# Rotary position embedding over heads, batch 16, sequence 512

A Trainium2 kernel in Tile, and a series of changes to it. Each change is traced through the code, then its result is given.

The kernel moves x through three SBUF tiles of 64 KiB per partition, each holding a pair of slabs in which partition p has 16 consecutive sequence rows, eight per slab. The cos and sin tables are spread to all 128 partitions by matmuls of a 0/±1 matrix `pick` with the bf16 tables, giving one table per slab parity h in `tabs`, with sin negated for the second half. For each pass the scalar engine casts fp32 rows in place to bf16 (`lo`), the vector engine forms the two products and the swapped add in `up`, and the scalar engine expands `up` back to fp32 over the same bytes. Loads and stores go out on the sync queue; `keep_in_program_order` fixes the issue order there and on the scalar engine, and the framework derives the semaphores from the recorded reads and writes. The place of slabs 0 and 1 is stored and reloaded with slabs 6 and 7.

## The reference

~~~python
import numpy as np
def setup_inputs():
    batch, seq, dim = 16, 512, 1024
    num_heads = 16
    return {
        "x": np.random.randn(batch, seq, dim).astype(np.float32),
        "cos": np.random.randn(seq, dim // num_heads // 2).astype(np.float32),
        "sin": np.random.randn(seq, dim // num_heads // 2).astype(np.float32),
        "num_heads": num_heads,
    }
def reference(x: np.ndarray, cos: np.ndarray, sin: np.ndarray, num_heads: int) -> np.ndarray:
    batch, seq, dim = x.shape
    head_dim = dim // num_heads
    half_dim = head_dim // 2
    x = x.reshape(batch, seq, num_heads, head_dim)
    x1, x2 = x[..., :half_dim], x[..., half_dim:]
    cos = cos[None, :, None, :]
    sin = sin[None, :, None, :]
    rotated = np.concatenate([
        x1 * cos - x2 * sin,
        x1 * sin + x2 * cos
    ], axis=-1)
    return rotated.astype(np.float32)
import numpy as _np_drawn
_drawn = setup_inputs
def setup_inputs():
    _np_drawn.random.seed(119921227)
    return _drawn()
~~~

## The kernel

This version passes the check below.

~~~python
import dataclasses
from contextlib import ExitStack
import concourse.bass as bass
import concourse.tile as tile
from concourse import bass_utils, masks, mybir
from concourse._compat import with_exitstack
@with_exitstack
def kernel_body(
    ctx: ExitStack,
    tc: tile.TileContext,
    x: bass.AP,
    cos: bass.AP,
    sin: bass.AP,
    num_heads: int,
    out: bass.AP,
):
    nc = tc.nc
    P = nc.NUM_PARTITIONS
    batch, seq, dim = x.shape
    nh = num_heads
    hd = dim // nh
    half = hd // 2
    bf16 = mybir.dt.bfloat16
    f32 = mybir.dt.float32
    nb = 2
    nslabs = batch // nb
    rpp = nb * seq // P
    W = rpp * dim
    TP = 16
    TS = P // TP
    TW = seq * half // TP
    out_flat = out.rearrange("b s h d -> b s (h d)")
    singles = ctx.enter_context(tc.tile_pool(name="singles", bufs=1))
    pairs = ctx.enter_context(tc.tile_pool(name="pairs", bufs=3))
    psum = ctx.enter_context(tc.tile_pool(
        name="psum", bufs=1, space=bass.MemoryType.PSUM))
    def view(t, offset, *dims):
        return dataclasses.replace(t, offset=t.offset + offset,
                                   ap=[t.ap[0], *[list(d) for d in dims]])
    places = [pairs.tile([P, 2 * W], f32, tag="pair", name="pair") for _ in range(3)]
    def here(s, n=1):
        return view(places[s // 2 % 3], s % 2 * W, (1, n * W))
    def there(t, s, n=1):
        return bass.AP(tensor=t.tensor, offset=t.offset + s // 2 * 2 * P * W + s % 2 * W,
                       ap=[[2 * W, P], [1, n * W]])
    def issue(out, in_):
        tc.keep_in_program_order(nc.sync.dma_start(out=out, in_=in_))
    def load(s, n=1, parts=slice(None)):
        issue(here(s, n)[parts], there(x, s, n)[parts])
    def store(s, n=1, parts=slice(None)):
        issue(there(out_flat, s, n)[parts], here(s, n)[parts])
    EVEN, ODD = slice(0, P, 2), slice(1, P, 2)
    load(0)
    cos_sb = singles.tile([P, TW], f32, tag="cos_sb")
    sin_sb = singles.tile([P, TW], f32, tag="sin_sb")
    for t, src in ((cos_sb, cos), (sin_sb, sin)):
        nc.vector.memset(t, 0.0)
        issue(t[::TS], bass.AP(
            tensor=src.tensor, offset=src.offset, ap=[[TW, TP], [1, TW]]))
    load(1)
    for s in (2, 4):
        for parts in (EVEN, ODD):
            load(s, 2, parts)
    pick = singles.tile([P, 4 * P], bf16, tag="pick")
    nc.gpsimd.memset(pick, 0.0)
    for e in range(2):
        for g in range(2):
            part = view(pick, (2 * e + g) * P + e, (2 * TP, P // (2 * TP)), (2, TP))
            nc.gpsimd.affine_select(
                out=part, in_=part, compare_op=mybir.AluOpType.not_equal,
                fill=1.0 - 2.0 * g, base=0, pattern=[[0, P // (2 * TP)], [-TS, TP]],
                channel_multiplier=1)
    tab1 = singles.tile([P, 2 * TW], bf16, tag="tab1")
    for i, t in enumerate((cos_sb, sin_sb)):
        nc.vector.tensor_copy(out=view(tab1, i * TW, (1, TW)), in_=t)
    accs, tabs = [], []
    for h in range(2):
        acc = psum.tile([P, 2 * rpp * hd], f32, tag=f"acc{h}", name="acc")
        for i in range(2):
            for f in range(2):
                for e in range(2):
                    nc.tensor.matmul(
                        view(acc, i * rpp * hd + f * half, (hd, rpp), (1, half)),
                        view(pick, (2 * e + i * f) * P, (1, P)),
                        view(tab1, i * TW + (2 * e + h) * rpp * half, (half, rpp), (1, half)),
                        start=e == 0, stop=e == 1)
        accs.append(acc)
        tabs.append(singles.tile([P, 2 * rpp * hd], bf16, tag=f"tab{h}", name="tab"))
    nc.vector.tensor_copy(out=tabs[0], in_=accs[0])
    passes = []
    for s in range(nslabs):
        r = 0
        for n in {0: (4, 4), nslabs - 1: (4, 2, 2)}.get(s, (rpp,)):
            passes.append((s, r, n))
            r += n
    def halves(u):
        s, r, n = u
        t = here(s).bitcast(bf16)
        return [view(t, (2 * r + i * n) * dim, (1, n * dim)) for i in range(2)]
    def cast(u):
        s, r, n = u
        copy(halves(u)[0], view(here(s), r * dim, (1, n * dim)))
    def copy(out, in_):
        tc.keep_in_program_order(nc.scalar.copy(out=out, in_=in_))
    for i, u in enumerate(passes):
        s, r, n = u
        if i == 0:
            cast(u)
            cast(passes[1])
            copy(tabs[1], accs[1])
            cast(passes[2])
        elif s > 0:
            for v in passes:
                if v[0] == s + 1:
                    cast(v)
        lo, up = halves(u)
        for t, a in ((up, 0), (lo, rpp * hd)):
            nc.vector.tensor_mul(
                out=t, in0=lo,
                in1=view(tabs[s % 2], a + r * hd, (hd, n), (0, nh), (1, hd)))
        nc.vector.tensor_add(
            out=up, in0=up, in1=view(lo, half, (hd, n * nh), (-half, 2), (1, half)))
        copy(view(here(s), r * dim, (1, n * dim)), up)
        if s == 1:
            for act in (store, load):
                for parts in (EVEN, ODD):
                    act(0 if act is store else 6, 2, parts)
        elif s % 2 and r + n == rpp:
            for parts in (EVEN, ODD) if s == 5 else (slice(None),):
                store(s - 1, 2, parts)
_INS = ['x', 'cos', 'sin', 'num_heads']
_OUTS = [((16, 512, 16, 64), 'float32')]
_NUMBERS = {'num_heads': 16}
def kernel(**inputs):
    import numpy as _np
    import concourse.bacc as _bacc
    import concourse.tile as _tile
    from concourse import mybir as _mybir
    from concourse.bass_utils import run_bass_kernel_spmd as _run
    nc = _bacc.Bacc("TRN2", target_bir_lowering=False, num_devices=1)
    arrays, args = {}, []
    for name in _INS:
        if name in _NUMBERS:
            args.append(_NUMBERS[name])
            continue
        a = _np.ascontiguousarray(inputs[name])
        if a.dtype.kind in "iu":
            a = a.astype(_np.int64)
        arrays[f"in_{name}_dram"] = a
        args.append(nc.dram_tensor(f"in_{name}_dram", a.shape, _mybir.dt.from_np(a.dtype), kind="ExternalInput").ap())
    for i, (shape, dtype) in enumerate(_OUTS):
        dt = _mybir.dt.from_np(_np.dtype(dtype))
        args.append(nc.dram_tensor(f"out_{i}_dram", shape, dt, kind="ExternalOutput").ap())
    with _tile.TileContext(nc) as tc:
        kernel_body(tc, *args)
    r = _run(nc, [arrays], core_ids=[0])
    got = tuple(r.results[0][f"out_{i}_dram"] for i in range(len(_OUTS)))
    return got[0]
~~~

## The check

Each version is built for the chip and then run in the instruction-level simulator with its race detector on. The run must end, and the outputs must be finite and agree with the reference within bounds. A version can fail by a data race (a PSUM bank conflict among them), a semaphore race, a deadlock, NaN or inf, wrong values, a read of memory that it has not written, or a refusal by the build. The simulator fills memory that was never written with NaN and refuses most reads of bytes that still belong to an earlier tile. Tile gives a tile its slot at its first write; tiles of one tag take their slots in the order in which the code first writes them, while other ready work may be reordered; a deadlock over slots is found when the kernel is built.

## Change 1, to the kernel above

~~~diff
--- before.py
+++ after.py
@@ -26,9 +26,9 @@
     nslabs = batch // nb
     rpp = nb * seq // P
     W = rpp * dim
-    TP = 16
+    TP = seq // (2 * rpp)
     TS = P // TP
-    TW = seq * half // TP
+    TW = 2 * rpp * half
     out_flat = out.rearrange("b s h d -> b s (h d)")
     singles = ctx.enter_context(tc.tile_pool(name="singles", bufs=1))
     pairs = ctx.enter_context(tc.tile_pool(name="pairs", bufs=3))
@@ -50,6 +50,13 @@
     def store(s, n=1, parts=slice(None)):
         issue(there(out_flat, s, n)[parts], here(s, n)[parts])
     EVEN, ODD = slice(0, P, 2), slice(1, P, 2)
+    blank = singles.tile([1, 3 * P], f32, tag="blank")
+    nc.vector.memset(view(blank, 0, (1, P)), 0.0)
+    for i, (t, src) in enumerate(((out_flat, None), (cos, 1), (sin, 2))):
+        far = bass.AP(tensor=t.tensor, offset=t.offset, ap=[[P, 1], [1, P]])
+        near = view(blank, i * P, (1, P))
+        tc.keep_in_program_order(nc.scalar.dma_start(
+            out=near if src else far, in_=far if src else near))
     load(0)
     cos_sb = singles.tile([P, TW], f32, tag="cos_sb")
     sin_sb = singles.tile([P, TW], f32, tag="sin_sb")
@@ -59,17 +66,15 @@
             tensor=src.tensor, offset=src.offset, ap=[[TW, TP], [1, TW]]))
     load(1)
     for s in (2, 4):
-        for parts in (EVEN, ODD):
-            load(s, 2, parts)
-    pick = singles.tile([P, 4 * P], bf16, tag="pick")
+        load(s, 2)
+    pick = singles.tile([P, 2 * P], bf16, tag="pick")
     nc.gpsimd.memset(pick, 0.0)
-    for e in range(2):
-        for g in range(2):
-            part = view(pick, (2 * e + g) * P + e, (2 * TP, P // (2 * TP)), (2, TP))
-            nc.gpsimd.affine_select(
-                out=part, in_=part, compare_op=mybir.AluOpType.not_equal,
-                fill=1.0 - 2.0 * g, base=0, pattern=[[0, P // (2 * TP)], [-TS, TP]],
-                channel_multiplier=1)
+    for g in range(2):
+        part = view(pick, g * P, (TP, P // TP), (1, TP))
+        nc.gpsimd.affine_select(
+            out=part, in_=part, compare_op=mybir.AluOpType.not_equal,
+            fill=1.0 - 2.0 * g, base=0, pattern=[[0, P // TP], [-TS, TP]],
+            channel_multiplier=1)
     tab1 = singles.tile([P, 2 * TW], bf16, tag="tab1")
     for i, t in enumerate((cos_sb, sin_sb)):
         nc.vector.tensor_copy(out=view(tab1, i * TW, (1, TW)), in_=t)
@@ -78,19 +83,19 @@
         acc = psum.tile([P, 2 * rpp * hd], f32, tag=f"acc{h}", name="acc")
         for i in range(2):
             for f in range(2):
-                for e in range(2):
-                    nc.tensor.matmul(
-                        view(acc, i * rpp * hd + f * half, (hd, rpp), (1, half)),
-                        view(pick, (2 * e + i * f) * P, (1, P)),
-                        view(tab1, i * TW + (2 * e + h) * rpp * half, (half, rpp), (1, half)),
-                        start=e == 0, stop=e == 1)
+                nc.tensor.matmul(
+                    view(acc, i * rpp * hd + f * half, (hd, rpp), (1, half)),
+                    view(pick, i * f * P, (1, P)),
+                    view(tab1, i * TW + h * rpp * half, (half, rpp), (1, half)),
+                    start=True, stop=True)
         accs.append(acc)
         tabs.append(singles.tile([P, 2 * rpp * hd], bf16, tag=f"tab{h}", name="tab"))
     nc.vector.tensor_copy(out=tabs[0], in_=accs[0])
+    LATE = 4
     passes = []
     for s in range(nslabs):
         r = 0
-        for n in {0: (4, 4), nslabs - 1: (4, 2, 2)}.get(s, (rpp,)):
+        for n in {0: (4, 4), 3: (LATE, rpp - LATE), nslabs - 1: (4, 2, 2)}.get(s, (rpp,)):
             passes.append((s, r, n))
             r += n
     def halves(u):
@@ -111,7 +116,7 @@
             cast(passes[2])
         elif s > 0:
             for v in passes:
-                if v[0] == s + 1:
+                if v[0] == s + 1 and v != (3, 0, LATE):
                     cast(v)
         lo, up = halves(u)
         for t, a in ((up, 0), (lo, rpp * hd)):
@@ -120,14 +125,19 @@
                 in1=view(tabs[s % 2], a + r * hd, (hd, n), (0, nh), (1, hd)))
         nc.vector.tensor_add(
             out=up, in0=up, in1=view(lo, half, (hd, n * nh), (-half, 2), (1, half)))
-        copy(view(here(s), r * dim, (1, n * dim)), up)
+        if s == 1:
+            m = (n - 1) * dim
+            copy(view(here(s), 0, (1, m)), view(up, 0, (1, m)))
+            cast((3, 0, LATE))
+            copy(view(here(s), m, (1, dim)), view(up, m, (1, dim)))
+        else:
+            copy(view(here(s), r * dim, (1, n * dim)), up)
         if s == 1:
             for act in (store, load):
                 for parts in (EVEN, ODD):
                     act(0 if act is store else 6, 2, parts)
         elif s % 2 and r + n == rpp:
-            for parts in (EVEN, ODD) if s == 5 else (slice(None),):
-                store(s - 1, 2, parts)
+            store(s - 1, 2)
 _INS = ['x', 'cos', 'sin', 'num_heads']
 _OUTS = [((16, 512, 16, 64), 'float32')]
 _NUMBERS = {'num_heads': 16}
~~~

The change repacks the tables into TP = 32 blocks with one matmul per quarter, adds small early DMAs through blank, splits slab 3 into two passes, and casts the first of them inside slab 1's split copy-out. Two things are to be checked: whether every pass, those of slabs 3 and 4 included, is cast exactly once, and whether slab 1's first copy-out leaves the rest of up intact.

`LATE` is 4, so `passes` holds (3, 0, 4) and (3, 4, 4) for slab 3. The s == 1 branch calls `cast((3, 0, LATE))`; at s == 2 the test `v != (3, 0, LATE)` leaves only (3, 4, 4). Each pass of slab 3 is cast once.

Slab 3 now runs the loop body twice, and each run enters `elif s > 0:` with s + 1 equal to 4. Each finds (4, 0, 8) and calls `cast(v)`. The first cast lays 8192 bf16 values over the first 16384 bytes of the 32768-byte slab. The second reads those bytes as 4096 fp32 words of two packed bf16 values each, so `lo[j]` becomes roughly x[2j + 1]. Rows 0 to 3 of slab 4 are rotated from wrong data.

Slab 1's first copy-out writes 7 * 1024 fp32 words, bytes 0 to 28672. The unread tail of `up` starts at byte 16384 + 14336 = 30720, so it stays intact. The second cast of slab 4 alone spoils the output.

Verdict: it gives wrong values.

Result: the version gave wrong values.

~~~text
output 0 (16, 512, 16, 64): relative error 3.559e-01 (under 2e-2 is asked for); farthest at (9, 50, 11, 21): 6.5 for -12.372306823730469
~~~

## Change 2, to the kernel above

~~~diff
--- before.py
+++ after.py
@@ -54,13 +54,18 @@
     cos_sb = singles.tile([P, TW], f32, tag="cos_sb")
     sin_sb = singles.tile([P, TW], f32, tag="sin_sb")
     for t, src in ((cos_sb, cos), (sin_sb, sin)):
-        nc.vector.memset(t, 0.0)
-        issue(t[::TS], bass.AP(
-            tensor=src.tensor, offset=src.offset, ap=[[TW, TP], [1, TW]]))
+        tc.keep_in_program_order(nc.scalar.dma_start(out=t[::TS], in_=bass.AP(
+            tensor=src.tensor, offset=src.offset, ap=[[TW, TP], [1, TW]])))
     load(1)
     for s in (2, 4):
         for parts in (EVEN, ODD):
             load(s, 2, parts)
+    i32 = mybir.dt.int32
+    keep = singles.tile([P, 1], i32, tag="keep")
+    nc.gpsimd.iota(keep, pattern=[[0, 1]], base=0, channel_multiplier=1)
+    nc.vector.tensor_single_scalar(keep, keep, TS - 1, op=mybir.AluOpType.bitwise_and)
+    nc.vector.tensor_scalar(keep, keep, 0, -1, op0=mybir.AluOpType.is_equal,
+                            op1=mybir.AluOpType.mult)
     pick = singles.tile([P, 4 * P], bf16, tag="pick")
     nc.gpsimd.memset(pick, 0.0)
     for e in range(2):
@@ -72,6 +77,9 @@
                 channel_multiplier=1)
     tab1 = singles.tile([P, 2 * TW], bf16, tag="tab1")
     for i, t in enumerate((cos_sb, sin_sb)):
+        bits = t.bitcast(i32)
+        nc.vector.tensor_tensor(out=bits, in0=bits, in1=view(keep, 0, (0, TW)),
+                                op=mybir.AluOpType.bitwise_and)
         nc.vector.tensor_copy(out=view(tab1, i * TW, (1, TW)), in_=t)
     accs, tabs = [], []
     for h in range(2):
@@ -126,8 +134,7 @@
                 for parts in (EVEN, ODD):
                     act(0 if act is store else 6, 2, parts)
         elif s % 2 and r + n == rpp:
-            for parts in (EVEN, ODD) if s == 5 else (slice(None),):
-                store(s - 1, 2, parts)
+            store(s - 1, 2)
 _INS = ['x', 'cos', 'sin', 'num_heads']
 _OUTS = [((16, 512, 16, 64), 'float32')]
 _NUMBERS = {'num_heads': 16}
~~~

The change drops the memsets of cos_sb and sin_sb, loads them from the scalar queue, clears the unloaded partitions by a bitwise AND with keep, and merges one store. Two things are to be checked: whether the AND may read the unwritten partitions of cos_sb and sin_sb and leaves them zero, and whether keep is all ones on exactly the partitions that t[::TS] loads.

With `nc.vector.memset(t, 0.0)` gone, the only writer of `cos_sb` ahead of the AND is the scalar-queue DMA into `t[::TS]`. TS is 8, so it fills partitions 0, 8, ..., 120, which is 16 of 128. `bits` spans the whole tile and `in0=bits` reads all 128 partitions, 112 of them never written. The check refuses this read by the AND, whatever the AND does with the value. The loop takes `cos_sb` first, so the run stops there; `sin_sb` has the same hole on the next trip.

`iota` puts p into `keep`. The AND with TS - 1 = 7 leaves p % 8, `is_equal` with 0 gives 1 on multiples of 8, and the factor -1 turns that into an int32 of all ones. Every other partition holds 0, so the mask matches `t[::TS]` exactly. The Trainium skill, in "DVE: scalar operands, raw-bit mode, write accounting and state across instructions", states that AND works exactly on raw bits, so a chip would produce zeros there; only the simulator's rule is broken.

Verdict: it reads memory that it has not written, or goes out of bounds.

Result: the version read memory that it had not written, or went out of bounds.

~~~text
RuntimeError: Attempt to read data for sbuf tensor cos_sb_68 (id: 9) accessed memory that's partially uninitialized
~~~

## Change 3, to the kernel above

~~~diff
--- before.py
+++ after.py
@@ -26,9 +26,8 @@
     nslabs = batch // nb
     rpp = nb * seq // P
     W = rpp * dim
-    TP = 16
-    TS = P // TP
-    TW = seq * half // TP
+    TP = seq // rpp
+    TW = rpp * half
     out_flat = out.rearrange("b s h d -> b s (h d)")
     singles = ctx.enter_context(tc.tile_pool(name="singles", bufs=1))
     pairs = ctx.enter_context(tc.tile_pool(name="pairs", bufs=3))
@@ -51,39 +50,36 @@
         issue(there(out_flat, s, n)[parts], here(s, n)[parts])
     EVEN, ODD = slice(0, P, 2), slice(1, P, 2)
     load(0)
-    cos_sb = singles.tile([P, TW], f32, tag="cos_sb")
-    sin_sb = singles.tile([P, TW], f32, tag="sin_sb")
+    cos_sb = singles.tile([TP, TW], f32, tag="cos_sb")
+    sin_sb = singles.tile([TP, TW], f32, tag="sin_sb")
     for t, src in ((cos_sb, cos), (sin_sb, sin)):
-        nc.vector.memset(t, 0.0)
-        issue(t[::TS], bass.AP(
+        issue(t, bass.AP(
             tensor=src.tensor, offset=src.offset, ap=[[TW, TP], [1, TW]]))
     load(1)
-    for s in (2, 4):
-        for parts in (EVEN, ODD):
-            load(s, 2, parts)
-    pick = singles.tile([P, 4 * P], bf16, tag="pick")
+    load(2, 2)
+    load(4, 2)
+    pick = singles.tile([TP, 4 * P], bf16, tag="pick")
     nc.gpsimd.memset(pick, 0.0)
-    for e in range(2):
+    for h in range(2):
         for g in range(2):
-            part = view(pick, (2 * e + g) * P + e, (2 * TP, P // (2 * TP)), (2, TP))
+            part = view(pick, (2 * h + g) * P, (TP // 2, 2 * P // TP), (1, TP // 2))
             nc.gpsimd.affine_select(
                 out=part, in_=part, compare_op=mybir.AluOpType.not_equal,
-                fill=1.0 - 2.0 * g, base=0, pattern=[[0, P // (2 * TP)], [-TS, TP]],
+                fill=1.0 - 2.0 * g, base=-h, pattern=[[0, 2 * P // TP], [-2, TP // 2]],
                 channel_multiplier=1)
-    tab1 = singles.tile([P, 2 * TW], bf16, tag="tab1")
+    tab1 = singles.tile([TP, 2 * TW], bf16, tag="tab1")
     for i, t in enumerate((cos_sb, sin_sb)):
-        nc.vector.tensor_copy(out=view(tab1, i * TW, (1, TW)), in_=t)
+        nc.gpsimd.tensor_copy(out=view(tab1, i * TW, (1, TW)), in_=t)
     accs, tabs = [], []
     for h in range(2):
         acc = psum.tile([P, 2 * rpp * hd], f32, tag=f"acc{h}", name="acc")
         for i in range(2):
             for f in range(2):
-                for e in range(2):
-                    nc.tensor.matmul(
-                        view(acc, i * rpp * hd + f * half, (hd, rpp), (1, half)),
-                        view(pick, (2 * e + i * f) * P, (1, P)),
-                        view(tab1, i * TW + (2 * e + h) * rpp * half, (half, rpp), (1, half)),
-                        start=e == 0, stop=e == 1)
+                nc.tensor.matmul(
+                    view(acc, i * rpp * hd + f * half, (hd, rpp), (1, half)),
+                    view(pick, (2 * h + i * f) * P, (1, P)),
+                    view(tab1, i * TW, (half, rpp), (1, half)),
+                    start=True, stop=True)
         accs.append(acc)
         tabs.append(singles.tile([P, 2 * rpp * hd], bf16, tag=f"tab{h}", name="tab"))
     nc.vector.tensor_copy(out=tabs[0], in_=accs[0])
~~~

The change packs the tables densely on TP = 64 partitions without memsets, selects rows by h through pick with one matmul each, casts tab1 on gpsimd, and merges loads. Two things are to be checked: whether each pick block for h sends table partition 2 * (p % 32) + h to output partition p with the right sign, and whether every byte of tab1 the matmuls read is written.

TP is 512 / 8 = 64 and TW is 256, so table partition q holds sequence rows 8q to 8q + 7. The block at `(2 * h + g) * P` is walked as columns 32a + k with a < 4 and k < 32. The selected expression is q - 2k - h, so the fill lands at q = 2k + h and column p reads partition 2 * (p % 32) + h. Slab parity h of partition p starts at row 16 * (p % 32) + 8h, which is that partition's first row. The fill is 1 - 2g and the matmul takes g = `i * f`, so only sin for the second half is negated.

The DMA fills all 64 * 256 elements of `cos_sb` and `sin_sb`. The two gpsimd copies then write columns 0 to 255 and 256 to 511 of `tab1`, and each matmul reads one such range on 64 partitions. `pick` is wholly written by its memset.

The f quarters share a bank, each with `start=True`. The Trainium skill ("PSUM — Partial Sum Buffer") states that this clears bits, not data, so the earlier quarter survives.

Verdict: it passes the check.

Result: the version passed the check.

## Change 4, on top of change 3

~~~diff
--- before.py
+++ after.py
@@ -26,8 +26,9 @@
     nslabs = batch // nb
     rpp = nb * seq // P
     W = rpp * dim
-    TP = seq // rpp
-    TW = rpp * half
+    TP = seq // (2 * rpp)
+    TS = P // TP
+    TW = 2 * rpp * half
     out_flat = out.rearrange("b s h d -> b s (h d)")
     singles = ctx.enter_context(tc.tile_pool(name="singles", bufs=1))
     pairs = ctx.enter_context(tc.tile_pool(name="pairs", bufs=3))
@@ -77,12 +78,14 @@
             for f in range(2):
                 nc.tensor.matmul(
                     view(acc, i * rpp * hd + f * half, (hd, rpp), (1, half)),
-                    view(pick, (2 * h + i * f) * P, (1, P)),
-                    view(tab1, i * TW, (half, rpp), (1, half)),
+                    view(pick, i * f * P, (1, P)),
+                    view(tab1, i * TW + h * rpp * half, (half, rpp), (1, half)),
                     start=True, stop=True)
         accs.append(acc)
         tabs.append(singles.tile([P, 2 * rpp * hd], bf16, tag=f"tab{h}", name="tab"))
     nc.vector.tensor_copy(out=tabs[0], in_=accs[0])
+    PART = 3 * dim
+    LAST = {1: dim, 3: dim // 2}
     passes = []
     for s in range(nslabs):
         r = 0
@@ -93,9 +96,14 @@
         s, r, n = u
         t = here(s).bitcast(bf16)
         return [view(t, (2 * r + i * n) * dim, (1, n * dim)) for i in range(2)]
-    def cast(u):
+    def cast(u, a=0, b=None):
         s, r, n = u
-        copy(halves(u)[0], view(here(s), r * dim, (1, n * dim)))
+        m = (n * dim if b is None else b) - a
+        copy(view(halves(u)[0], a, (1, m)), view(here(s), r * dim + a, (1, m)))
+    def copy_out(u, a=0, b=None):
+        s, r, n = u
+        m = (n * dim if b is None else b) - a
+        copy(view(here(s), r * dim + a, (1, m)), view(halves(u)[1], a, (1, m)))
     def copy(out, in_):
         tc.keep_in_program_order(nc.scalar.copy(out=out, in_=in_))
     for i, u in enumerate(passes):
@@ -105,10 +113,10 @@
             cast(passes[1])
             copy(tabs[1], accs[1])
             cast(passes[2])
-        elif s > 0:
+        elif s > 0 and not r:
             for v in passes:
                 if v[0] == s + 1:
-                    cast(v)
+                    cast(v, PART if v[0] == 3 else 0)
         lo, up = halves(u)
         for t, a in ((up, 0), (lo, rpp * hd)):
             nc.vector.tensor_mul(
@@ -116,14 +124,22 @@
                 in1=view(tabs[s % 2], a + r * hd, (hd, n), (0, nh), (1, hd)))
         nc.vector.tensor_add(
             out=up, in0=up, in1=view(lo, half, (hd, n * nh), (-half, 2), (1, half)))
-        copy(view(here(s), r * dim, (1, n * dim)), up)
         if s == 1:
+            copy_out(u, 0, n * dim - LAST[s])
+            cast((3, 0, rpp), 0, PART)
+            copy_out(u, n * dim - LAST[s])
             for act in (store, load):
                 for parts in (EVEN, ODD):
                     act(0 if act is store else 6, 2, parts)
-        elif s % 2 and r + n == rpp:
-            for parts in (EVEN, ODD) if s == 5 else (slice(None),):
-                store(s - 1, 2, parts)
+        elif s == 3:
+            copy_out(u, 0, n * dim - LAST[s])
+        else:
+            copy_out(u)
+        if s == 4:
+            copy_out((3, 0, rpp), rpp * dim - LAST[3])
+            store(2, 2)
+        elif s > 4 and s % 2 and r + n == rpp:
+            store(s - 1, 2)
 _INS = ['x', 'cos', 'sin', 'num_heads']
 _OUTS = [((16, 512, 16, 64), 'float32')]
 _NUMBERS = {'num_heads': 16}
~~~

The change halves TP, doubles TW, moves the h choice from pick to a tab1 offset, and splits the cast of slab 3 and the copy-outs of slabs 1 and 3, delaying store(2, 2). Two things are to be checked: whether the pick columns the matmuls read select table partition p % TP for output p, and whether the split casts and copy_out calls overwrite no element still to be read.

TP is now 32 and TW is 512, so table partition q holds rows 16q to 16q + 15, and output p needs partition p % 32 with the offset `h * rpp * half`. The loop that builds `pick` is unaltered: each block is walked as columns 16a + k with a < 8 and k < 16, filled where q = 2k + h. The matmuls read `view(pick, i * f * P, (1, P))`, the two h = 0 blocks, so output p receives partition 2 * (p % 16). This equals p % 32 only when p % 32 is 0. Output partition 2, for example, gets rows 64 to 79 in place of 32 to 47.

Slab 3's first cast writes bytes 0 to 6144, while its second reads fp32 from byte 12288 on. Slab 1's first copy-out ends at byte 28672, below the unread `up` at 30720. Slab 3's ends at 30720, below 31744, and its tail is copied before `store(2, 2)`. The splits lose nothing, but 31 of every 32 partitions rotate by the wrong angles.

Verdict: it gives wrong values.

Result: the version gave wrong values.

~~~text
output 0 (16, 512, 16, 64): relative error 1.400e+00 (under 2e-2 is asked for); farthest at (12, 42, 5, 29): -13.375 for 12.520942687988281
~~~

## Change 5, to the kernel above

~~~diff
--- before.py
+++ after.py
@@ -26,9 +26,9 @@
     nslabs = batch // nb
     rpp = nb * seq // P
     W = rpp * dim
-    TP = 16
+    TP = seq // (2 * rpp)
     TS = P // TP
-    TW = seq * half // TP
+    TW = 2 * rpp * half
     out_flat = out.rearrange("b s h d -> b s (h d)")
     singles = ctx.enter_context(tc.tile_pool(name="singles", bufs=1))
     pairs = ctx.enter_context(tc.tile_pool(name="pairs", bufs=3))
@@ -50,6 +50,13 @@
     def store(s, n=1, parts=slice(None)):
         issue(there(out_flat, s, n)[parts], here(s, n)[parts])
     EVEN, ODD = slice(0, P, 2), slice(1, P, 2)
+    blank = singles.tile([1, 3 * P], f32, tag="blank")
+    nc.vector.memset(view(blank, 0, (1, P)), 0.0)
+    for i, (t, src) in enumerate(((out_flat, None), (cos, 1), (sin, 2))):
+        far = bass.AP(tensor=t.tensor, offset=t.offset, ap=[[P, 1], [1, P]])
+        near = view(blank, i * P, (1, P))
+        tc.keep_in_program_order(nc.scalar.dma_start(
+            out=near if src else far, in_=far if src else near))
     load(0)
     cos_sb = singles.tile([P, TW], f32, tag="cos_sb")
     sin_sb = singles.tile([P, TW], f32, tag="sin_sb")
@@ -59,17 +66,15 @@
             tensor=src.tensor, offset=src.offset, ap=[[TW, TP], [1, TW]]))
     load(1)
     for s in (2, 4):
-        for parts in (EVEN, ODD):
-            load(s, 2, parts)
-    pick = singles.tile([P, 4 * P], bf16, tag="pick")
+        load(s, 2)
+    pick = singles.tile([P, 2 * P], bf16, tag="pick")
     nc.gpsimd.memset(pick, 0.0)
-    for e in range(2):
-        for g in range(2):
-            part = view(pick, (2 * e + g) * P + e, (2 * TP, P // (2 * TP)), (2, TP))
-            nc.gpsimd.affine_select(
-                out=part, in_=part, compare_op=mybir.AluOpType.not_equal,
-                fill=1.0 - 2.0 * g, base=0, pattern=[[0, P // (2 * TP)], [-TS, TP]],
-                channel_multiplier=1)
+    for g in range(2):
+        part = view(pick, g * P, (TP, P // TP), (1, TP))
+        nc.gpsimd.affine_select(
+            out=part, in_=part, compare_op=mybir.AluOpType.not_equal,
+            fill=1.0 - 2.0 * g, base=0, pattern=[[0, P // TP], [-TS, TP]],
+            channel_multiplier=1)
     tab1 = singles.tile([P, 2 * TW], bf16, tag="tab1")
     for i, t in enumerate((cos_sb, sin_sb)):
         nc.vector.tensor_copy(out=view(tab1, i * TW, (1, TW)), in_=t)
@@ -78,12 +83,11 @@
         acc = psum.tile([P, 2 * rpp * hd], f32, tag=f"acc{h}", name="acc")
         for i in range(2):
             for f in range(2):
-                for e in range(2):
-                    nc.tensor.matmul(
-                        view(acc, i * rpp * hd + f * half, (hd, rpp), (1, half)),
-                        view(pick, (2 * e + i * f) * P, (1, P)),
-                        view(tab1, i * TW + (2 * e + h) * rpp * half, (half, rpp), (1, half)),
-                        start=e == 0, stop=e == 1)
+                nc.tensor.matmul(
+                    view(acc, i * rpp * hd + f * half, (hd, rpp), (1, half)),
+                    view(pick, i * f * P, (1, P)),
+                    view(tab1, i * TW + h * rpp * half, (half, rpp), (1, half)),
+                    start=True, stop=True)
         accs.append(acc)
         tabs.append(singles.tile([P, 2 * rpp * hd], bf16, tag=f"tab{h}", name="tab"))
     nc.vector.tensor_copy(out=tabs[0], in_=accs[0])
~~~

The change repacks the tables into TP = 32 blocks so that one matmul replaces each accumulating pair, merges loads, and adds three small early DMAs through blank, one of which writes zeros to out_flat. Two things are to be checked: whether pick and the tab1 offset give output partition p the table rows of block p % TP, and whether the zero write lands before store(0, 2, parts) writes those bytes.

TP is 32, TS is 4 and TW is 512, so partition 4k of `tab1` holds sequence rows 16k to 16k + 15. Each `pick` block is walked as columns 32a + k with a < 4 and k < 32, filled where the partition equals 4k. Output p thus reads partition 4 * (p % 32), and the offset `h * rpp * half` = 256h skips eight rows, giving row 16 * (p % 32) + 8h as the slabs need. The other partitions are zero from the memset.

The zero DMA writes elements 0 to 127 of `out_flat` from the memset part of `blank`. `store(0, 2, parts)` with EVEN writes the same elements from partition 0. They sit on different queues, and the Trainium skill ("DMA: Bandwidth & Descriptors") says only a completion semaphore orders two DMAs. Both views name the same DRAM tensor, so the recorded write-after-write makes the later store wait.

The `singles` pool needs 2 + 2 + 0.5 + 2 + 2 + 1.5 = 10 KiB beside the 192 KiB of `pairs`, which fits the roughly 208 KiB usable.

Verdict: it passes the check.

Result: the version passed the check.

## Change 6, on top of change 5

~~~diff
--- before.py
+++ after.py
@@ -61,22 +61,32 @@
     cos_sb = singles.tile([P, TW], f32, tag="cos_sb")
     sin_sb = singles.tile([P, TW], f32, tag="sin_sb")
     for t, src in ((cos_sb, cos), (sin_sb, sin)):
-        nc.vector.memset(t, 0.0)
-        issue(t[::TS], bass.AP(
-            tensor=src.tensor, offset=src.offset, ap=[[TW, TP], [1, TW]]))
+        tc.keep_in_program_order(nc.scalar.dma_start(out=t[::TS], in_=bass.AP(
+            tensor=src.tensor, offset=src.offset, ap=[[TW, TP], [1, TW]])))
     load(1)
     for s in (2, 4):
-        load(s, 2)
-    pick = singles.tile([P, 2 * P], bf16, tag="pick")
+        for parts in (EVEN, ODD):
+            load(s, 2, parts)
+    i32 = mybir.dt.int32
+    keep = singles.tile([P, 1], i32, tag="keep")
+    nc.gpsimd.iota(keep, pattern=[[0, 1]], base=0, channel_multiplier=1)
+    nc.vector.tensor_single_scalar(keep, keep, TS - 1, op=mybir.AluOpType.bitwise_and)
+    nc.vector.tensor_scalar(keep, keep, 0, -1, op0=mybir.AluOpType.is_equal,
+                            op1=mybir.AluOpType.mult)
+    pick = singles.tile([P, 4 * P], bf16, tag="pick")
     nc.gpsimd.memset(pick, 0.0)
-    for g in range(2):
-        part = view(pick, g * P, (TP, P // TP), (1, TP))
-        nc.gpsimd.affine_select(
-            out=part, in_=part, compare_op=mybir.AluOpType.not_equal,
-            fill=1.0 - 2.0 * g, base=0, pattern=[[0, P // TP], [-TS, TP]],
-            channel_multiplier=1)
+    for e in range(2):
+        for g in range(2):
+            part = view(pick, (2 * e + g) * P + e, (2 * TP, P // (2 * TP)), (2, TP))
+            nc.gpsimd.affine_select(
+                out=part, in_=part, compare_op=mybir.AluOpType.not_equal,
+                fill=1.0 - 2.0 * g, base=0, pattern=[[0, P // (2 * TP)], [-TS, TP]],
+                channel_multiplier=1)
     tab1 = singles.tile([P, 2 * TW], bf16, tag="tab1")
     for i, t in enumerate((cos_sb, sin_sb)):
+        bits = t.bitcast(i32)
+        nc.vector.tensor_tensor(out=bits, in0=bits, in1=view(keep, 0, (0, TW)),
+                                op=mybir.AluOpType.bitwise_and)
         nc.vector.tensor_copy(out=view(tab1, i * TW, (1, TW)), in_=t)
     accs, tabs = [], []
     for h in range(2):
@@ -130,8 +140,7 @@
                 for parts in (EVEN, ODD):
                     act(0 if act is store else 6, 2, parts)
         elif s % 2 and r + n == rpp:
-            for parts in (EVEN, ODD) if s == 5 else (slice(None),):
-                store(s - 1, 2, parts)
+            store(s - 1, 2)
 _INS = ['x', 'cos', 'sin', 'num_heads']
 _OUTS = [((16, 512, 16, 64), 'float32')]
 _NUMBERS = {'num_heads': 16}
~~~

The change replaces the memsets of cos_sb and sin_sb by a bitwise AND with keep, moves their loads to the scalar queue, rebuilds pick in four blocks by e and g, and splits or merges some DMAs. Two things are to be checked: whether the pick blocks that the matmuls read select partition TS * (p % TP) for every output p, and whether the AND zeroes every unloaded partition.

In the version it starts from TP is 32 and TS is 4, and the matmuls read `view(pick, i * f * P, (1, P))`, that is blocks 0 and 1. In the new loop those are the e = 0 blocks, walked as columns 64a + 2k with k < 32 and filled at partition 4k. An even p selects table block (p % 64) / 2 where p % 32 is needed, and odd columns stay zero. This would give wrong outputs, but it takes effect only in the matmuls.

Without the memset, the only writer of `cos_sb` ahead of the AND is the DMA into `t[::TS]`, partitions 0, 4, ..., 124. `in0=bits` covers all 128 partitions, so 96 are read unwritten. `keep` is right: p & 3 is 0 on the loaded partitions alone, giving -1 there and 0 elsewhere. The AND would clear the rest on a chip, yet the check refuses the read itself.

That AND on `cos_sb` feeds the copy into `tab1`, which the matmuls read, so the run stops before the `pick` fault can show.

Verdict: it reads memory that it has not written, or goes out of bounds.

Result: the version read memory that it had not written, or went out of bounds.

~~~text
RuntimeError: Attempt to read data for sbuf tensor cos_sb_73 (id: 10) accessed memory that's partially uninitialized
~~~
